# A change to a kernel

A Trainium2 kernel in Tile. Each change is traced through the code before it is run; then its result is given, and at the end why.

## The inputs

From the reference program:

~~~python
D_MODEL = 2048
BATCH = 1
SEQ = 512
DEPTH = 1
N_MIXERS = 4
D_FF = 4 * D_MODEL
NORM_EPS = 1e-6
FNET_GROUPS = 8
FNET_GC = D_MODEL // FNET_GROUPS
CONV_WIDTH = 31
GRID_W = 64
NA_HEADS = 16
NA_HEAD_DIM = D_MODEL // NA_HEADS
NA_WIN_H = 8
NA_WIN_W = 16
NA_QCOLS = 16
NA_KBAND = 2 * NA_WIN_W
S5_GC = 16
S5_GROUPS = D_MODEL // S5_GC
S5_STATE = 64
kernel_name = "hybrid_fnet_conformer_natten_s5_encoder"
~~~

The reference program's inputs, by name, type and shape:

~~~text
x: float32 [1, 512, 2048]
mix_norm: float32 [1, 2048]
fnet_w: float32 [1, 2048, 2048]
fnet_b: float32 [1, 2048]
conv_w_in: float32 [0, 2048, 4096]
conv_b_in: float32 [0, 4096]
conv_w_dw: float32 [0, 31, 2048]
conv_b_dw: float32 [0, 2048]
conv_ln_g: float32 [0, 2048]
conv_ln_b: float32 [0, 2048]
conv_w_out: float32 [0, 2048, 2048]
conv_b_out: float32 [0, 2048]
na_w_qkv: float32 [0, 2048, 6144]
na_q_gain: float32 [0, 128]
na_k_gain: float32 [0, 128]
na_rpb: float32 [0, 16, 15, 31]
na_w_o: float32 [0, 2048, 2048]
s5_w_in: float32 [0, 2048, 2048]
s5_a_re: float32 [0, 2, 128, 64]
s5_a_im: float32 [0, 2, 128, 64]
s5_log_dt: float32 [0, 2, 128]
s5_b_re: float32 [0, 2, 128, 64, 16]
s5_b_im: float32 [0, 2, 128, 64, 16]
s5_c_re: float32 [0, 2, 128, 16, 64]
s5_c_im: float32 [0, 2, 128, 16, 64]
s5_d: float32 [0, 128, 16]
s5_w_glu: float32 [0, 2048, 4096]
mlp_norm: float32 [1, 2048]
mlp_w1: float32 [1, 2048, 8192]
mlp_w2: float32 [1, 8192, 2048]
~~~

## The kernel

This version passes the check below.

~~~python
from contextlib import ExitStack
import numpy as np
import concourse.bass as bass
import concourse.tile as tile
from concourse import mybir
from concourse._compat import with_exitstack
F32 = mybir.dt.float32
F32R = mybir.dt.float32r
AF = mybir.ActivationFunctionType
ALU = mybir.AluOpType
P = 128
S = 512
D = 2048
DFF = 8192
G = 8
GC = D // G
EPS = 1e-6
NP = 258
NQ = 256
NT = P + 2 + P
NF = D // P
NE = 8
ZR = 40
AHEAD = 2
WARM = 10
WL0_AFTER = 11
FOLDS = (4, 5, 6, 7)
LOWS = (9, 9)
START = "zxc"
ADDED = (0, 1, 2)
SUM_AT = 5
HIGH0 = (6, 7)
SPLIT_WX = 11
X_COLS = 3
X_SPLIT = 5
HIGH1 = 2
LOW1 = (3, 3)
RAW_V = (0, 2, 4)
ORDERED = (mybir.EngineType.PE, mybir.EngineType.Activation, mybir.EngineType.DVE, mybir.EngineType.Pool)
NU = 64
BLK = 7 * 256
T1, T3, T2, T4, B11, B21, B22, B12 = range(8)
PRODUCTS = (("P1", 0, 0, B11), ("P2", 0, 1, B21), ("P4", 0, 2, T4), ("P6", 1, 2, T2), ("P7", 1, 0, T3), ("P5", 1, 1, T1), ("P3", 1, 3, B22))
ORTHO = 1.0 / float(np.sqrt(S * GC))
_A = np.arange(128)
_B = np.r_[128, 255:128:-1]
_GROUPS = np.arange(G)[:, None] * GC
_COLS = (_GROUPS[:, :, None] + np.stack([_A, _B])[None]).ravel()
_HALF = np.arange(128)
_FIRST = np.r_[_HALF, 128, 256 - _HALF[1:]]
_ORDER = np.r_[_FIRST, S - _FIRST[1:], 256]
_C1 = [("cc", P + 1), ("ss", P - 1)]
_C2 = [("tab", 4 * NT), ("zq", 1), ("sx", 1)]
_C3 = [("ex", G * P)]
def _offsets(parts):
    off, at = {}, 0
    for name, n in parts:
        off[name] = at
        at += n
    return off, at
def _constants():
    c = np.arange(P)
    odd = (c % 2).astype(np.float64)
    cc = np.cos(2 * np.pi * ((c[:, None] * c[None, :]) % GC) / GC)
    cc[0] = 1 - odd
    cc[:, 0] = 1 - odd
    ss = np.sin(2 * np.pi * ((c[:, None] * c[None, :]) % GC) / GC)
    c1 = [cc, odd[:, None], ss[:, 1:]]
    kp = np.r_[_HALF, 128, 0]
    kq = np.r_[128, _HALF[1:]]
    tabs = []
    for t in range(4):
        n = _ORDER.reshape(2, P, 2)[t // 2, :, t % 2, None]
        tabs += [np.cos(2 * np.pi * ((n * kp) % S) / S) * ORTHO, np.sin(2 * np.pi * ((n * kq) % S) / S) * ORTHO]
    zq = np.ones((P, 1))
    zq[0] = 0.0
    sx = np.where((np.arange(P)[:, None] % 16) < G, 1.0, -1.0)
    c2 = [*tabs, zq, sx]
    ex = np.zeros((P, G, P))
    for g in range(G):
        ex[g, g] = odd
        ex[32 + g, g] = odd
    c3 = [ex.reshape(P, G * P)]
    return [np.concatenate(v, 1).astype(np.float32) for v in ([np.eye(P)], c1, c2, c3)]
@with_exitstack
def fnet_mlp_kernel(ctx: ExitStack, tc, xt, xz, g2t, bt, wl, wx, w1, w2, c0, c1, c2, c3, act_d, out):
    nc = tc.nc
    small = ctx.enter_context(tc.tile_pool(name="small", bufs=1))
    wraw = ctx.enter_context(tc.tile_pool(name="wraw", bufs=2))
    wspl = ctx.enter_context(tc.tile_pool(name="wspl", bufs=2))
    tmp = ctx.enter_context(tc.tile_pool(name="tmp", bufs=1))
    mix = ctx.enter_context(tc.tile_pool(name="mix", bufs=2))
    ps = ctx.enter_context(tc.tile_pool(name="ps", bufs=8, space=bass.MemoryType.PSUM))
    keep = ctx.enter_context(tc.tile_pool(name="keep", bufs=1))
    def f32(t):
        return t.bitcast(F32)
    def bank():
        return ps.tile([P, 512], F32, name="ps")
    def load_w(src):
        raw = wraw.tile([P, D], F32, name="raw", tag="raw")
        nc.sync.dma_start(out=raw, in_=src)
        return raw
    def w_tiles():
        hi = wspl.tile([P, D], F32R, name="w_hi", tag="w_hi")
        lo = wspl.tile([P, D], F32R, name="w_lo", tag="w_lo")
        return hi, lo
    def split_w(raw, hi=None, lo=None):
        if hi is None:
            hi, lo = w_tiles()
        nc.scalar.copy(out=hi, in_=raw)
        nc.vector.tensor_tensor(out=lo, in0=raw, in1=f32(hi), op=ALU.subtract)
        return hi, lo
    def mm3(out_ps, l_hi, l_lo, r_hi, r_lo, start, stop):
        nc.tensor.matmul(out_ps, l_hi, r_hi, start=start, stop=False)
        nc.tensor.matmul(out_ps, l_hi, r_lo, start=False, stop=False)
        nc.tensor.matmul(out_ps, l_lo, r_hi, start=False, stop=stop)
    def rsqrt(v, r, y, t):
        nc.scalar.activation(out=t, in_=v, func=AF.Sqrt)
        nc.vector.reciprocal(out=y, in_=t)
        nc.vector.tensor_tensor(out=t, in0=y, in1=y, op=ALU.mult)
        nc.vector.tensor_tensor(out=t, in0=t, in1=v, op=ALU.mult)
        nc.vector.tensor_scalar(out=t, in0=t, scalar1=-0.5, scalar2=1.5, op0=ALU.mult, op1=ALU.add)
        nc.vector.tensor_tensor(out=r, in0=y, in1=t, op=ALU.mult)
        return r
    def in_program_order(first):
        info = mybir.DependencyInfo(mybir.DependencyClass.NoSync, mybir.DependencyReason.DATA)
        ahead = {}
        for ins in nc.cur_bb.bb.instructions[first:]:
            if ins.engine in ORDERED:
                if ins.engine in ahead:
                    tc.add_manual_dep(ins, ahead[ins.engine], info, reason="program order")
                ahead[ins.engine] = ins.name
    start = len(nc.cur_bb.bb.instructions)
    warm = small.tile([P, 1], F32, name="warm")
    nc.vector.memset(warm, 1.0)
    nc.scalar.activation(out=warm, in_=warm, func=AF.Sqrt)
    all_ones = small.tile([P, P], F32, name="all_ones")
    nc.vector.memset(all_ones, 1.0)
    idle_ps = bank()
    for _ in range(WARM):
        nc.tensor.matmul(idle_ps[:, :P], all_ones, all_ones, start=True, stop=True)
    sums = tmp.tile([P, D], F32, name="sums")
    c0_sb = small.tile([P, P + NF], F32, name="c0_sb")
    g2_sb = small.tile([P, NF], F32, name="g2_sb")
    b_sb = small.tile([P, NF], F32, name="b_sb")
    blk_a = ctx.enter_context(tc.tile_pool(name="blk_a", bufs=3, side="right"))
    def columns(n):
        t = blk_a.tile([P, 3602], F32R, name="cols", tag="blk_a")
        at = 0
        def take(w):
            nonlocal at
            at += w
            return t[:, at - w:at]
        return take
    take = [columns(i) for i in range(3)]
    p_hi = [take[0](NP) for g in range(G)]
    p_lo = [take[1](NP) for g in range(G)]
    qs = [take[g // 5](NQ) for g in range(15)] + [take[2](NQ)]
    q_hi, q_lo = qs[:G], qs[G:]
    xs = take[0](NP)
    wxs = take[2](D)
    ph = tc.alloc_tile_pool(name="ph", bufs=1, side="right")
    ph2 = tc.alloc_tile_pool(name="ph2", bufs=2, side="right")
    o1, n1 = _offsets(_C1)
    o2, n2 = _offsets(_C2)
    o3, n3 = _offsets(_C3)
    ident, g1_sb = c0_sb[:, :P], c0_sb[:, P:]
    c1_sb = ph.tile([P, n1], F32, name="c1_sb")
    c2_sb = ph.tile([P, n2], F32, name="c2_sb")
    ex_r = ph.tile([P, G * P], F32R, name="ex_r")
    x3 = [keep.tile([P, 3, S], F32, name="x3", tag="x3", bufs=5) for _ in range(5)]
    x1 = [x3[f // 3][:, f % 3] for f in range(NF - 1)] + [keep.tile([P, S], F32, name="x15", tag="x15")]
    xz_sb = ph.tile([P, 2 * S + 2], F32, name="xz_sb")
    z8 = ph.tile([P, S], F32R, name="z8")
    wx_raw = ph.tile([P, 256], F32, name="wx_raw")
    wx_hi = ph.tile([P, 256], F32R, name="wx_hi")
    wx_lo = ph.tile([P, 256], F32R, name="wx_lo")
    early_raw = []
    nc.sync.dma_start(out=c0_sb, in_=c0)
    nc.scalar.dma_start(out=x1[1], in_=xt[P:2 * P, :])
    for what in START:
        if what == "x":
            nc.sync.dma_start(out=x1[0], in_=xt[0:P, :])
        elif what == "z":
            nc.scalar.dma_start(out=xz_sb[0:ZR], in_=xz)
        elif what == "c":
            nc.sync.dma_start(out=c1_sb, in_=c1)
    for f in range(2, NF):
        nc.sync.dma_start(out=x1[f], in_=xt[f * P:(f + 1) * P, :])
        if f == WL0_AFTER:
            early_raw.append(load_w(wl[0]))
    nc.vector.memset(f32(ex_r), 0.0)
    nc.vector.memset(f32(z8), 0.0)
    nc.gpsimd.memset(f32(wxs), 0.0)
    nc.gpsimd.dma_start(out=ex_r[0:ZR], in_=c3[0:ZR, o3["ex"]:o3["ex"] + G * P])
    for t in [*p_hi, *p_lo, xs]:
        nc.gpsimd.memset(f32(t)[:, 257:NP], 0.0)
    nc.sync.dma_start(out=c2_sb, in_=c2)
    nc.sync.dma_start(out=wx_raw, in_=wx.rearrange("r (b c) -> (r b) c", b=8))
    early_raw.append(load_w(wl[1]))
    ccx = c1_sb[:, o1["cc"]:o1["cc"] + P + 1]
    ssx = c1_sb[:, o1["ss"]:o1["ss"] + P - 1]
    tab = c2_sb[:, o2["tab"]:o2["tab"] + 4 * NT]
    zq = c2_sb[:, o2["zq"]:o2["zq"] + 1]
    sx = c2_sb[:, o2["sx"]:o2["sx"] + 1]
    def chunk(v, t):
        return v.rearrange("p (h k q) -> p h q k", h=2, q=2)[:, t // 2, t % 2]
    H = D // 2
    raw = ph.tile([P, G, 4, 256], F32, name="raw")
    ms = ph.tile([P, 4, G], F32, name="ms")
    ones = ph.tile([P, 2], F32, name="ones")
    nc.vector.memset(ones, 1.0)
    nc.vector.memset(ms, 0.0)
    quads = [wspl.tile([P, D], F32, name=f"sq{i}", tag=("w_hi", "w_lo")[i]) for i in range(2)]
    added = [quads[i // 4][:, i % 4 * S:(i % 4 + 1) * S] for i in range(8)]
    def add_squares(g):
        if g in ADDED:
            i = 2 * ADDED.index(g)
            for k in (0, 1):
                if i + k:
                    nc.vector.tensor_tensor(out=added[0], in0=added[0], in1=added[i + k], op=ALU.add)
    def square_sums():
        vp = bank()[:, :8]
        for t in range(4):
            nc.tensor.matmul(vp[:, 2 * t:2 * t + 2], chunk(added[0], t), ones, start=True, stop=True)
        nc.vector.tensor_copy(out=ms[:, :, ADDED[0]], in_=vp.rearrange("p (t k) -> p t k", k=2)[:, :, 0])
    def transposes(g):
        if g in ADDED:
            return None
        tp = [bank(), bank()]
        for i in range(2):
            for t in range(4):
                o = (t % 2) * 256 + i * P
                nc.tensor.transpose(out=tp[t // 2][:, o:o + P], in_=chunk(x1[2 * g + i], t), identity=ident)
        return tp
    def squares(g, tp):
        if g in ADDED:
            i = 2 * ADDED.index(g)
            for k in (0, 1):
                nc.scalar.activation(out=added[i + k], in_=x1[2 * g + k], func=AF.Square)
            return
        for t in range(4):
            v = tp[t // 2][:, t % 2 * 256:t % 2 * 256 + 256]
            nc.scalar.activation(out=v, in_=v, func=AF.Square, accum_out=ms[:, t, g:g + 1])
    def fold_channels(g):
        xa, xb = x1[2 * g], x1[2 * g + 1]
        s = ph2.tile([P, S], F32, name="s", tag="s")
        ee = ph2.tile([P, S], F32, name="ee")
        oo = ph2.tile([P, S], F32, name="oo")
        ga = g1_sb[:, 2 * g:2 * g + 1]
        nc.scalar.mul(out=s, in_=xb, mul=g1_sb[:, 2 * g + 1:2 * g + 2])
        nc.vector.scalar_tensor_tensor(out=oo, in0=xa, scalar=ga, in1=s, op0=ALU.mult, op1=ALU.subtract)
        zeros = zero_rows() if g == 0 else iter([])
        next(zeros, None)
        nc.vector.scalar_tensor_tensor(out=ee, in0=xa, scalar=ga, in1=s, op0=ALU.mult, op1=ALU.add)
        next(zeros, None)
        return ee, oo
    def zero_rows():
        z0, z1 = xz_sb[0:ZR, 0:S], xz_sb[0:ZR, S:2 * S]
        nc.scalar.mul(out=z1, in_=z1, mul=xz_sb[0:ZR, 2 * S + 1:2 * S + 2])
        nc.vector.scalar_tensor_tensor(
            out=z0, in0=z0, scalar=xz_sb[0:ZR, 2 * S:2 * S + 1], in1=z1, op0=ALU.mult, op1=ALU.subtract
        )
        yield
        nc.scalar.copy(out=z8[0:ZR], in_=z0)
        nc.vector.tensor_tensor(out=z8[32:ZR], in0=z0[32:ZR], in1=f32(z8)[32:ZR], op=ALU.subtract)
        yield
    def channel_dft(g, ee, oo):
        banks = [bank(), bank()]
        for t in range(4):
            o = (t % 2) * 256 + P + 1
            nc.tensor.matmul(banks[t // 2][:, o:o + P - 1], chunk(oo, t), ssx, start=True, stop=True)
        yield
        for t in range(4):
            o = (t % 2) * 256
            pb = banks[t // 2]
            nc.tensor.matmul(pb[:, o:o + P + 1], chunk(ee, t), ccx, start=True, stop=False)
            nc.tensor.matmul(pb[:, o:o + P], chunk(z8, t), ex_r[:, g * P:(g + 1) * P], start=False, stop=True)
        yield banks
    def keep_raw(g, banks):
        for h in range(2):
            copy = nc.vector.tensor_copy if h == 0 and g in RAW_V else nc.scalar.copy
            copy(out=raw[:, g, 2 * h:2 * h + 2], in_=banks[h].rearrange("p (t k) -> p t k", t=2))
    def split_wx():
        nc.scalar.copy(out=wx_hi, in_=wx_raw)
        nc.vector.tensor_tensor(out=wx_lo, in0=wx_raw, in1=f32(wx_hi), op=ALU.subtract)
        for o, part in ((0, wx_hi), (32, wx_hi), (64, wx_lo)):
            nc.gpsimd.dma_start(out=wxs[o:o + 2 * G].rearrange("r (b c) -> r b c", b=8), in_=part)
    def scale_tables():
        mv = ph.tile([P, 4], F32, name="mv")
        nc.vector.reduce_sum(out=mv, in_=ms, axis=mybir.AxisListType.X)
        nc.vector.tensor_scalar(out=mv, in0=mv, scalar1=1.0 / D, scalar2=EPS, op0=ALU.mult, op1=ALU.add)
        r1 = rsqrt(mv, *(ph.tile([P, 4], F32, name=f"{v}1") for v in ("r", "y", "t")))
        for t in (1, 0, 2, 3):
            ts = tab[:, t * NT:(t + 1) * NT]
            if t % 3:
                nc.vector.tensor_scalar(out=ts, in0=ts, scalar1=r1[:, t:t + 1], scalar2=None, op0=ALU.mult)
            else:
                nc.scalar.mul(out=ts, in_=ts, mul=r1[:, t:t + 1])
    def parity_products(lhs, lo, width):
        bk = bank()
        outs = bk[:, 0:width], bk[:, width:2 * width]
        for odd in (1, 0):
            for t in (odd, 3 - odd):
                nc.tensor.matmul(outs[odd], lhs(t), tab[:, t * NT + lo:t * NT + lo + width], start=t < 2, stop=t >= 2)
        return outs
    def cos_columns(even, odd, tag="ee"):
        full = ph2.tile([P, NP], F32, name="full", tag=tag)
        nc.vector.tensor_tensor(out=full[:, 0:P], in0=even[:, 0:P], in1=odd[:, 0:P], op=ALU.add)
        nc.vector.tensor_tensor(out=full[:, P + 1:256], in0=even[:, 1:P], in1=odd[:, 1:P], op=ALU.subtract)
        nc.vector.tensor_tensor(
            out=full[:, P:257:P], in0=even[:, P:P + 2], in1=odd[:, P:P + 2], op=ALU.subtract
        )
        return full[:, :257]
    def sin_columns(even, odd):
        full = ph2.tile([P, NP], F32, name="full", tag="oo")
        nc.vector.tensor_tensor(out=full[:, 0:P], in0=odd, in1=even, op=ALU.add)
        nc.vector.tensor_tensor(out=full[:, P:256], in0=odd, in1=even, op=ALU.subtract)
        return full[:, :256]
    def odd_columns(odd_ps):
        odd = ph2.tile([P, P + 2], F32, name="odd", tag="odd", bufs=4)[:, :odd_ps.shape[1]]
        nc.scalar.copy(out=odd, in_=odd_ps)
        return odd
    def position_dft(g):
        cp = parity_products(lambda t: raw[:, g, t, 0:P], 0, P + 2)
        sp = parity_products(lambda t: raw[:, g, t, P:], P + 2, P)
        return cp, sp
    def position_columns(cp, sp):
        c_odd, s_odd = odd_columns(cp[1]), odd_columns(sp[1])
        return cos_columns(cp[0], c_odd), sin_columns(sp[0], s_odd)
    def position_split(g, fp, fq):
        nc.scalar.copy(out=p_hi[g][:, :257], in_=fp)
        nc.scalar.mul(out=q_hi[g], in_=fq, mul=zq)
        nc.vector.tensor_tensor(out=p_lo[g][:, :257], in0=fp, in1=f32(p_hi[g])[:, :257], op=ALU.subtract)
        nc.vector.scalar_tensor_tensor(out=q_lo[g], in0=fq, scalar=zq, in1=f32(q_hi[g]), op0=ALU.mult, op1=ALU.subtract)
    def fold_parts(raw_w, n):
        fw = sums[:, n % 2 * H:(n % 2 + 1) * H]
        nc.vector.tensor_tensor(out=fw, in0=raw_w[:, :H], in1=raw_w[:, H:], op=ALU.add)
        yield
        nc.vector.tensor_tensor(out=raw_w[:, :H], in0=raw_w[:, :H], in1=raw_w[:, H:], op=ALU.subtract)
        yield fw, raw_w[:, :H]
    def fold(f):
        if f < NF:
            return list(fold_parts(load_w(wl[f]), f))[1]
        return None
    def split_high(hi, src, parts=(0, 1)):
        w = src[0].shape[1]
        for i in parts:
            nc.scalar.copy(out=hi[:, i * w:(i + 1) * w], in_=src[i])
    def split_low(src, hi, lo, i):
        w = src[0].shape[1]
        cs = slice(i * w, (i + 1) * w)
        nc.vector.tensor_tensor(out=lo[:, cs], in0=src[i], in1=f32(hi[:, cs]), op=ALU.subtract)
    channels = {}
    pending = {}
    folded = {}
    w_split = {}
    folds = [fold_parts(v, n) for n, v in enumerate(early_raw)]
    def fold_step(i):
        v = next(folds[i // 2])
        if i % 2:
            folded[i // 2] = v
    def fillers(g):
        if g == SPLIT_WX:
            split_wx()
        for i in range(4):
            if g == FOLDS[i]:
                fold_step(i)
        if g == HIGH0[0]:
            w_split[0] = w_tiles()
        for i in range(2):
            if g == HIGH0[i]:
                split_high(w_split[0][0], folded[0], (i,))
        for i in range(2):
            if g == LOWS[i]:
                split_low(folded[0], *w_split[0], i)
    channels[0] = fold_channels(0)
    tps = {0: transposes(0)}
    dft0 = channel_dft(0, *channels.pop(0))
    next(dft0)
    tps[1] = transposes(1)
    for g in range(G):
        if g and g + 1 < G:
            tps[g + 1] = transposes(g + 1)
        if g + 1 < G:
            channels[g + 1] = fold_channels(g + 1)
        squares(g, tps.pop(g))
        if g == G - 1:
            scale_tables()
        if g >= AHEAD:
            keep_raw(g - AHEAD, pending.pop(g - AHEAD))
        add_squares(g)
        if g == SUM_AT and ADDED:
            square_sums()
        *_, pending[g] = dft0 if g == 0 else channel_dft(g, *channels.pop(g))
        fillers(g)
    fillers(8)
    for g in sorted(pending)[:-1]:
        keep_raw(g, pending.pop(g))
    fillers(9)
    banks_f = (bank(), bank())
    def linear_p(f, gs, mp):
        hi, lo = w_split[f]
        for g in gs:
            cs = slice(g * P, (g + 1) * P)
            mm3(mp[:, :NP], hi[:, cs], lo[:, cs], p_hi[g], p_lo[g], g == 0, False)
    def linear_x(f, mp):
        nc.tensor.matmul(mp[:, :NP], wxs[:, f * P:(f + 1) * P], xs, start=False, stop=True)
    def linear_q(f, gs, mq):
        hi, lo = w_split[f]
        for g in gs:
            cs = slice(H + g * P, H + (g + 1) * P)
            mm3(mq[:, :NQ], hi[:, cs], lo[:, cs], q_hi[g], q_lo[g], g == 0, g == G - 1)
    mp, mq = banks_f
    xcol = ph.tile([P, 4, 16, G], F32, name="xcol")
    src = raw[:, :, :, P].rearrange("p g t -> p t g").unsqueeze(2)
    pend = {g: position_dft(g) for g in range(2)}
    cols = {}
    for g in range(G + 1):
        if g < G:
            cols[g] = position_columns(*pend.pop(g))
        if g == 0:
            keep_raw(G - 1, pending.pop(G - 1))
            nc.vector.tensor_copy(out=xcol, in_=src.broadcast_to([P, 4, 16, G]))
        fillers(g + 10)
        if g == HIGH1:
            w_split[1] = w_tiles()
            split_high(w_split[1][0], folded[1], (0,))
        if g == HIGH1 + 1:
            split_high(w_split[1][0], folded[1], (1,))
        for i in range(2):
            if g == LOW1[i]:
                split_low(folded[1], *w_split[1], i)
        if g:
            position_split(g - 1, *cols.pop(g - 1))
        if g == X_COLS:
            full = cos_columns(even, odd_columns(odd), "s")
        if g == X_SPLIT:
            nc.scalar.mul(out=xs[:, :257], in_=full, mul=sx)
            nc.vector.scalar_tensor_tensor(
                out=xs[32:64, :257], in0=full[32:64], scalar=sx[32:64], in1=f32(xs)[32:64, :257], op0=ALU.mult, op1=ALU.subtract
            )
        if g + 2 < G:
            pend[g + 2] = position_dft(g + 2)
        if g == 0:
            even, odd = parity_products(lambda t: xcol[:, t].rearrange("p a b -> p (a b)"), 0, P + 2)
        if g:
            linear_p(0, [g - 1], mp)
            linear_q(0, [g - 1], mq)
        if g == G:
            linear_x(0, mp)
    nc.sync.dma_start(out=g2_sb, in_=g2t)
    nc.sync.dma_start(out=b_sb, in_=bt)
    ph2.release()
    ph.release()
    blk_b = ctx.enter_context(tc.tile_pool(name="blk_b", bufs=5, side="right"))
    def block(i):
        return (blk_a if i % 8 < 3 else blk_b).tile(
            [P, 2 * BLK], F32R, name="blk", tag="blk_a" if i % 8 < 3 else "blk_b"
        )
    total = bank()
    half = [None] * 9
    pairs = [None] * 8
    def squares_at(f):
        return half[min(f // 2, 6)][:, 2 * (f % 2):2 * (f % 2) + 2]
    def half_scaled(f):
        if f % 2 == 0:
            half[f // 2] = mix.tile([P, 8, 256], F32, name="halves", tag="mix")
        to = half[f // 2][:, B11:B12 + 1:B12 - B11] if f % 2 == 0 else half[f // 2][:, B21:B22 + 1]
        nc.scalar.mul(out=to, in_=x1[f].rearrange("p (t k) -> p t k", t=2), mul=g2_sb[:, f:f + 1])
    def square(f):
        nc.scalar.activation(out=squares_at(f), in_=x1[f].rearrange("p (t k) -> p t k", t=2), func=AF.Square)
    def add_square(f):
        nc.tensor.matmul(total, all_ones, squares_at(f), start=f == 0, stop=f == NF - 1)
    def sub(out, a, b):
        return nc.vector.tensor_tensor(out=out, in0=a, in1=b, op=ALU.subtract)
    def add(out, a, b):
        return nc.vector.tensor_tensor(out=out, in0=a, in1=b, op=ALU.add)
    def combine(t, made):
        w = t.shape[2]
        sub(made[:, T1:T3 + 1], t[:, B12].unsqueeze(1).broadcast_to([P, 2, w]), t[:, B11:B22 + 1:2])
        sub(made[:, T2], t[:, B11], made[:, T3])
        sub(made[:, T4], t[:, B21], made[:, T2])
    def make_pair(i):
        t = half[i]
        combine(t, t)
        pairs[i] = block(i + 3)
        hi, lo = (pairs[i][:, k * BLK:(k + 1) * BLK] for k in range(2))
        src = t[:, :B12].rearrange("p s k -> p (s k)")
        nc.scalar.copy(out=hi, in_=src)
        sub(lo, src, f32(hi))
    def evacuate(f, mp, mq):
        bf = b_sb[:, f:f + 1]
        xx = x1[f]
        both = bass.AP(tensor=mp.tensor, offset=mp.offset, ap=[mp.ap[0], (1, 2), (1, 256)])
        xv = xx.rearrange("p (t k) -> p t k", t=2)
        yield nc.vector.scalar_tensor_tensor(out=xv, in0=both, scalar=bf, in1=xv, op0=ALU.add, op1=ALU.add)
        yield nc.vector.tensor_tensor(out=xx[:, 1:256], in0=xx[:, 1:256], in1=mq[:, 1:256], op=ALU.subtract)
        yield nc.vector.tensor_tensor(out=xx[:, 256:511], in0=xx[:, 256:511], in1=mq[:, 1:256], op=ALU.add)
    raws = {}
    quads_of = {}
    def load_unit(n):
        if n < NU:
            raws[n] = load_w(w1[n])
    def prepare(n):
        if n >= NU:
            return
        r = raws.pop(n).rearrange("p (s k) -> p s k", s=4)
        c = sums.rearrange("p (s k) -> p s k", s=4)
        hi = [keep.tile([P, 3, S], F32R, name="a_hi", tag="x3", bufs=5), wspl.tile([P, 4, S], F32R, name="b_hi", tag="w_hi")]
        lo = [keep.tile([P, 3, S], F32R, name="a_lo", tag="x3", bufs=5), wspl.tile([P, 4, S], F32R, name="b_lo", tag="w_lo")]
        nc.scalar.copy(out=hi[0], in_=r[:, :3])
        sub(c[:, 0], r[:, 3], r[:, 0])
        add(c[:, 2], c[:, 0], r[:, 2])
        add(c[:, 1], r[:, 3], r[:, 2])
        sub(c[:, 3], r[:, 1], c[:, 2])
        yield
        nc.scalar.copy(out=hi[1], in_=c)
        sub(lo[0], r[:, :3], f32(hi[0]))
        sub(lo[1], c, f32(hi[1]))
        quads_of[n] = hi, lo
        yield
    def multiply(n, banks):
        hi, lo = quads_of.pop(n)
        u = n % 4
        for name, part, slot, mov in PRODUCTS:
            if u == 0:
                banks[name] = bank()
            for v in range(2):
                out_ps = banks[name][:, v * 256:(v + 1) * 256]
                for k in range(2):
                    cs = slice((2 * k + v) * P, (2 * k + v + 1) * P)
                    w_hi, w_lo = hi[part][:, slot, cs], lo[part][:, slot, cs]
                    b = pairs[2 * u + k]
                    m_hi, m_lo = b[:, mov * 256:(mov + 1) * 256], b[:, BLK + mov * 256:BLK + (mov + 1) * 256]
                    first, end = u == 0 and k == 0, u == 3 and k == 1
                    for i, (w, m) in enumerate(((w_hi, m_hi), (w_hi, m_lo), (w_lo, m_hi))):
                        nc.tensor.matmul(
                            out_ps, w, m, start=first and v == 0 and i == 0, stop=end and v == 1 and i == 2, skip_group_check=True
                        )
    def first_copy(banks, act):
        nc.scalar.copy(out=act[:, 0], in_=banks["P1"])
    def gather(banks, act):
        c11, c21, c22, c12 = (act[:, i] for i in range(4))
        add(c12, banks["P6"], c11)
        add(c11, banks["P2"], c11)
        add(c22, banks["P7"], c12)
        add(c21, banks["P4"], c22)
        add(c12, banks["P5"], c12)
        add(c22, banks["P5"], c22)
        add(c12, banks["P3"], c12)
    def activate(p, act, r2):
        for h in range(2):
            v = act[:, 2 * h:2 * h + 2].rearrange("p s (t k) -> p (s t) k", t=2)
            rr = r2[:, h * 256:(h + 1) * 256].unsqueeze(1).broadcast_to([P, 4, 256])
            nc.vector.scalar_tensor_tensor(out=v, in0=v, scalar=0.0, in1=rr, op0=ALU.max, op1=ALU.mult)
        nc.scalar.activation(out=act, in_=act, func=AF.Square)
        nc.scalar.dma_start(out=act_d[p].rearrange("p (s k) -> p s k", s=4), in_=act)
    folded[2] = fold(2)
    for f in range(NF):
        if f:
            mp, mq = bank(), bank()
            gs = range(G)
            linear_p(f, gs, mp)
            linear_x(f, mp)
            linear_q(f, gs, mq)
            add_square(f - 1)
        n = f + 2
        if n < NF:
            w_split[n] = w_tiles()
            split_high(w_split[n][0], folded[n])
        if f == NF - 1:
            unit = prepare(0)
            next(unit)
            next(unit)
        ev = evacuate(f, mp, mq)
        for i in range(2):
            next(ev)
            if n < NF:
                split_low(folded[n], *w_split[n], i)
        for _ in ev:
            pass
        if f < 14:
            half_scaled(f)
        square(f)
        nc.sync.dma_start(out=out[f * P:(f + 1) * P, :], in_=x1[f])
        if f + 3 < NF:
            folded[f + 3] = fold(f + 3)
        if f % 2 == 0 and 2 <= f < 12:
            make_pair(f // 2 - 1)
        if f == NF - 3:
            load_unit(0)
            load_unit(1)
    add_square(NF - 1)
    load_unit(2)
    def norm_scale():
        yt = mix.tile([P, 4, S], F32, name="yt", tag="mix")
        nc.vector.tensor_scalar(out=yt[:, 3], in0=total, scalar1=1.0 / D, scalar2=EPS, op0=ALU.mult, op1=ALU.add)
        return rsqrt(yt[:, 3], keep.tile([P, S], F32, name="r2", tag="x15"), yt[:, 1], yt[:, 2])
    loaded = {}
    ready = {}
    def load_act(p, t=None):
        if p < 16:
            loaded[p] = mix.tile([P, 4, S], F32, name="a_raw", tag="mix") if t is None else t
            nc.scalar.dma_start(out=loaded[p], in_=act_d[p].rearrange("p (s k) -> p s k", s=4))
    def split_act(p):
        if p >= 16:
            return
        src = loaded.pop(p)
        hi, lo = (block(2 * p + k + 3)[:, :4 * S].rearrange("p (s k) -> p s k", s=4) for k in range(2))
        nc.scalar.copy(out=hi, in_=src)
        sub(lo, src, f32(hi))
        ready[p] = hi, lo
    def positions(t, k):
        v = k % 2 * 256
        return t[:, 0:4:3, v:v + 256] if k < 2 else t[:, 1:3, v:v + 256]
    split2 = {}
    NG = 64
    def load2(m):
        if m < NG:
            raws[m] = load_w(w2[m])
    def prepare2(m):
        if m < NG:
            split2[m] = split_w(raws.pop(m))
    banks, act = {}, None
    done = None
    for n in range(NU):
        p, u = divmod(n, 4)
        if n:
            load_unit(n + 2)
        if n == NU - 2:
            load2(0)
        if n == NU - 1:
            load2(1)
            load_act(0, mix.tile([P, 4, S], F32, name="a_raw", tag="mix"))
            load_act(1, sums.rearrange("p (s k) -> p s k", s=4))
        unit = prepare(n + 1)
        next(unit, None)
        multiply(n, banks)
        if u == 3:
            act = mix.tile([P, 4, S], F32, name="act", tag="mix")
            first_copy(banks, act)
        next(unit, None)
        if n == 0:
            make_pair(5)
            half_scaled(14)
            half_scaled(15)
        if n == 1:
            make_pair(6)
            make_pair(7)
        if n == 2:
            r2 = norm_scale()
        if n == NU - 1:
            prepare2(0)
            split_act(0)
            split_act(1)
        if u == 0 and done:
            activate(*done, r2)
            done = None
        if u == 3:
            gather(banks, act)
            done = p, act
    activate(*done, r2)
    for m in range(NG):
        e, dp = divmod(m, 8)
        load2(m + 2)
        if dp in (0, 2):
            load_act(2 * e + 2 + dp // 2)
        prepare2(m + 1)
        if dp in (4, 6):
            split_act(2 * e + 2 + dp // 2 - 2)
        hi, lo = split2.pop(m)
        yp = [bank(), bank()]
        last = m == NG - 1
        order = [(k, u) for u in range(2) for k in range(8)] if last else [(k, u) for k in range(8) for u in range(2)]
        for k, u in order:
            cs = slice(k * 256 + u * P, k * 256 + (u + 1) * P)
            a_hi, a_lo = (positions(t, k % 4) for t in ready[2 * e + k // 4])
            mm3(yp[u], hi[:, cs], lo[:, cs], a_hi, a_lo, k == 0, k == 7)
        ys = keep.tile([P, 3, S], F32, name="ys", tag="x3", bufs=5)
        for u in range(2):
            nc.scalar.copy(out=ys[:, u], in_=yp[u])
            if last:
                nc.gpsimd.dma_start(out=out[(2 * dp + u) * P:(2 * dp + u + 1) * P, :], in_=ys[:, u], accum_op=ALU.add)
        if not last:
            to = out[2 * dp * P:(2 * dp + 2) * P, :].rearrange("(u p) s -> p u s", p=P)
            nc.gpsimd.dma_start(out=to, in_=ys[:, :2], accum_op=ALU.add)
    in_program_order(start)
def _quads(w):
    q = w.reshape(4, 2, 2, P, 16, 2, 2, P).transpose(4, 0, 3, 5, 2, 1, 6, 7)
    q = np.stack([q[:, :, :, 0, 0], q[:, :, :, 0, 1], q[:, :, :, 1, 1], q[:, :, :, 1, 0]], 3)
    return q.reshape(NU, P, D)
def kernel(**inputs):
    import concourse.bacc as bacc
    from concourse.bass_utils import run_bass_kernel_spmd
    x = np.asarray(inputs["x"])[0]
    wf = np.asarray(inputs["fnet_w"])[0][:, _COLS]
    w1 = np.asarray(inputs["mlp_w1"])[0][_COLS]
    w2 = np.asarray(inputs["mlp_w2"])[0][:, _COLS]
    g1 = np.asarray(inputs["mix_norm"])[0]
    xt = x.T[:, _ORDER]
    wf4 = wf.reshape(G, GC, NF, P)
    c0, c1, c2, c3 = _constants()
    xz = np.zeros((ZR, 2 * S + 2), x.dtype)
    for o in (0, 32):
        xz[o:o + G] = np.concatenate([xt[0::GC], xt[128::GC], g1[0::GC, None], g1[128::GC, None]], 1)
    arrays = {
        "xt": xt[_COLS],
        "xz": xz,
        "g2t": np.asarray(inputs["mlp_norm"])[0][_COLS].reshape(NF, P).T,
        "bt": np.asarray(inputs["fnet_b"])[0][_COLS].reshape(NF, P).T,
        "wl": np.stack([wf4[:, _A], wf4[:, _B]]).transpose(3, 2, 0, 1, 4).reshape(NF, P, D),
        "wx": np.concatenate([wf[0::GC], wf[128::GC]]),
        "w1": _quads(w1),
        "w2": w2.reshape(NE, 8, P, 8, 256).transpose(0, 3, 2, 1, 4).reshape(NE * 8, P, D),
        "c0": np.concatenate([c0, g1[_COLS].reshape(NF, P).T], 1),
        "c1": c1,
        "c2": c2,
        "c3": c3,
    }
    arrays = {f"in_{k}": np.ascontiguousarray(v) for k, v in arrays.items()}
    nc = bacc.Bacc("TRN2", target_bir_lowering=False, num_devices=1, dynamic_dma_scratch_size=4096)
    args = [
        nc.dram_tensor(k, v.shape, mybir.dt.from_np(v.dtype), kind="ExternalInput").ap()
        for k, v in arrays.items()
    ]
    args.append(nc.dram_tensor("act_d", (16, P, D), F32).ap())
    args.append(nc.dram_tensor("out_0", (D, S), F32, kind="ExternalOutput").ap())
    with tile.TileContext(nc) as tc:
        fnet_mlp_kernel(tc, *args)
    res = run_bass_kernel_spmd(nc, [arrays], core_ids=[0]).results[0]["out_0"]
    full = np.empty((S, D), np.float32)
    full[np.ix_(_ORDER, _COLS)] = res.T
    return full[None]
~~~

## The check

Each version is built for the chip and then run in the instruction-level simulator with its race detector on. The run must end, and the outputs must be finite and agree with the reference within bounds. A version can fail by a data race, a semaphore race, a deadlock, NaN or inf, wrong values, a read of memory that it has not written, or a refusal by the build. The simulator fills memory that was never written with NaN and refuses most reads of bytes that still belong to an earlier tile. Tile gives a tile its slot at its first write; tiles of one tag take their slots in the order in which the code first writes them, while other ready work may be reordered; a deadlock over slots is found when the kernel is built.

## Change 1, to the kernel above

~~~diff
--- before.py
+++ after.py
@@ -39,7 +39,7 @@
 ORDERED = (mybir.EngineType.PE, mybir.EngineType.Activation, mybir.EngineType.DVE, mybir.EngineType.Pool)
 NU = 64
 BLK = 7 * 256
-T1, T3, T2, T4, B11, B21, B22, B12 = range(8)
+T1, T3, B11, T4, T2, B21, B22, B12 = range(8)
 PRODUCTS = (("P1", 0, 0, B11), ("P2", 0, 1, B21), ("P4", 0, 2, T4), ("P6", 1, 2, T2), ("P7", 1, 0, T3), ("P5", 1, 1, T1), ("P3", 1, 3, B22))
 ORTHO = 1.0 / float(np.sqrt(S * GC))
 _A = np.arange(128)
@@ -459,36 +459,48 @@
             [P, 2 * BLK], F32R, name="blk", tag="blk_a" if i % 8 < 3 else "blk_b"
         )
     total = bank()
-    half = [None] * 9
     pairs = [None] * 8
-    def squares_at(f):
-        return half[min(f // 2, 6)][:, 2 * (f % 2):2 * (f % 2) + 2]
-    def half_scaled(f):
+    sq = [None] * NF
+    def square(f):
+        if f % 4 == 0:
+            tile4 = mix.tile([P, 4, S], F32, name="sq", tag="mix")
+            sq[f:f + 4] = [tile4[:, i] for i in range(4)]
+        nc.scalar.activation(out=sq[f], in_=x1[f], func=AF.Square)
+    def add_square(f):
+        for t in range(4):
+            nc.tensor.matmul(
+                total[:, 2 * t:2 * t + 2], sq[f][:, t * P:(t + 1) * P], all_ones[:, :2],
+                start=f == 0 and t == 0, stop=f == NF - 1 and t == 3, skip_group_check=True,
+            )
+    def split_pos(f):
         if f % 2 == 0:
-            half[f // 2] = mix.tile([P, 8, 256], F32, name="halves", tag="mix")
-        to = half[f // 2][:, B11:B12 + 1:B12 - B11] if f % 2 == 0 else half[f // 2][:, B21:B22 + 1]
-        nc.scalar.mul(out=to, in_=x1[f].rearrange("p (t k) -> p t k", t=2), mul=g2_sb[:, f:f + 1])
-    def square(f):
-        nc.scalar.activation(out=squares_at(f), in_=x1[f].rearrange("p (t k) -> p t k", t=2), func=AF.Square)
-    def add_square(f):
-        nc.tensor.matmul(total, all_ones, squares_at(f), start=f == 0, stop=f == NF - 1)
+            pairs[f // 2] = block(f // 2 + 3)
+        o = (B21 if f % 2 else B11) * 256
+        hi, lo = (pairs[f // 2][:, k * BLK + o:k * BLK + o + S] for k in range(2))
+        nc.scalar.mul(out=hi, in_=x1[f], mul=g2_sb[:, f:f + 1])
+        yield
+        nc.vector.scalar_tensor_tensor(out=lo, in0=x1[f], scalar=g2_sb[:, f:f + 1], in1=f32(hi), op0=ALU.mult, op1=ALU.subtract)
+        yield
     def sub(out, a, b):
         return nc.vector.tensor_tensor(out=out, in0=a, in1=b, op=ALU.subtract)
     def add(out, a, b):
         return nc.vector.tensor_tensor(out=out, in0=a, in1=b, op=ALU.add)
-    def combine(t, made):
-        w = t.shape[2]
-        sub(made[:, T1:T3 + 1], t[:, B12].unsqueeze(1).broadcast_to([P, 2, w]), t[:, B11:B22 + 1:2])
-        sub(made[:, T2], t[:, B11], made[:, T3])
-        sub(made[:, T4], t[:, B21], made[:, T2])
+    def combined(t):
+        return t[:, :6].rearrange("p (a b) k -> p a (b k)", a=2)[:, :, :S]
     def make_pair(i):
-        t = half[i]
-        combine(t, t)
-        pairs[i] = block(i + 3)
-        hi, lo = (pairs[i][:, k * BLK:(k + 1) * BLK] for k in range(2))
-        src = t[:, :B12].rearrange("p s k -> p (s k)")
-        nc.scalar.copy(out=hi, in_=src)
-        sub(lo, src, f32(hi))
+        t = mix.tile([P, 8, 256], F32, name="halves", tag="mix")
+        for f in (2 * i, 2 * i + 1):
+            to = t[:, B21:B22 + 1] if f % 2 else t[:, B11:B12 + 1:B12 - B11]
+            nc.scalar.mul(out=to, in_=x1[f].rearrange("p (t k) -> p t k", t=2), mul=g2_sb[:, f:f + 1])
+        sub(t[:, T1:T3 + 1], t[:, B12].unsqueeze(1).broadcast_to([P, 2, 256]), t[:, B11:B22 + 1:B22 - B11])
+        sub(t[:, T2], t[:, B11], t[:, T3])
+        sub(t[:, T4], t[:, B21], t[:, T2])
+        hi, lo = (combined(pairs[i][:, k * BLK:(k + 1) * BLK].rearrange("p (s k) -> p s k", k=256)) for k in range(2))
+        yield
+        nc.scalar.copy(out=hi, in_=combined(t))
+        yield
+        sub(lo, combined(t), f32(hi))
+        yield
     def evacuate(f, mp, mq):
         bf = b_sb[:, f:f + 1]
         xx = x1[f]
@@ -505,6 +517,9 @@
     def prepare(n):
         if n >= NU:
             return
+        if n < 4:
+            quads_of[n] = split_w(raws.pop(n))
+            return
         r = raws.pop(n).rearrange("p (s k) -> p s k", s=4)
         c = sums.rearrange("p (s k) -> p s k", s=4)
         hi = [keep.tile([P, 3, S], F32R, name="a_hi", tag="x3", bufs=5), wspl.tile([P, 4, S], F32R, name="b_hi", tag="w_hi")]
@@ -520,6 +535,21 @@
         sub(lo[1], c, f32(hi[1]))
         quads_of[n] = hi, lo
         yield
+    def multiply_plain(n, banks):
+        hi, lo = quads_of.pop(n)
+        for i, parts in enumerate(((0, 1), (3, 2))):
+            for v in range(2):
+                if n == 0:
+                    banks[i, v] = bank()
+                for k in range(2):
+                    for j, part in enumerate(parts):
+                        o = part * S + (2 * k + v) * P
+                        b = pairs[2 * n + k]
+                        at = (B21 if j else B11) * 256
+                        mm3(
+                            banks[i, v], hi[:, o:o + P], lo[:, o:o + P], b[:, at:at + S], b[:, BLK + at:BLK + at + S],
+                            n == 0 and k == 0 and j == 0, n == 3 and k == 1 and j == 1,
+                        )
     def multiply(n, banks):
         hi, lo = quads_of.pop(n)
         u = n % 4
@@ -549,8 +579,15 @@
         add(c12, banks["P5"], c12)
         add(c22, banks["P5"], c22)
         add(c12, banks["P3"], c12)
+    def gather_plain(banks, act, r2):
+        for i in range(2):
+            for v in range(2):
+                o = v * 256
+                to = act[:, 1:3, o:o + 256] if i else act[:, 0:4:3, o:o + 256]
+                two = [t.rearrange("p (t k) -> p t k", t=2) for t in (banks[i, v], r2)]
+                nc.vector.scalar_tensor_tensor(out=to, in0=two[0], scalar=0.0, in1=two[1], op0=ALU.max, op1=ALU.mult)
     def activate(p, act, r2):
-        for h in range(2):
+        for h in range(2 if p else 0):
             v = act[:, 2 * h:2 * h + 2].rearrange("p s (t k) -> p (s t) k", t=2)
             rr = r2[:, h * 256:(h + 1) * 256].unsqueeze(1).broadcast_to([P, 4, 256])
             nc.vector.scalar_tensor_tensor(out=v, in0=v, scalar=0.0, in1=rr, op0=ALU.max, op1=ALU.mult)
@@ -564,15 +601,14 @@
             linear_p(f, gs, mp)
             linear_x(f, mp)
             linear_q(f, gs, mq)
-            add_square(f - 1)
+        if f > 1:
+            add_square(f - 2)
         n = f + 2
         if n < NF:
             w_split[n] = w_tiles()
             split_high(w_split[n][0], folded[n])
         if f == NF - 1:
-            unit = prepare(0)
-            next(unit)
-            next(unit)
+            list(prepare(0))
         ev = evacuate(f, mp, mq)
         for i in range(2):
             next(ev)
@@ -580,23 +616,35 @@
                 split_low(folded[n], *w_split[n], i)
         for _ in ev:
             pass
-        if f < 14:
-            half_scaled(f)
+        pos = split_pos(f)
+        next(pos)
         square(f)
         nc.sync.dma_start(out=out[f * P:(f + 1) * P, :], in_=x1[f])
         if f + 3 < NF:
             folded[f + 3] = fold(f + 3)
-        if f % 2 == 0 and 2 <= f < 12:
-            make_pair(f // 2 - 1)
+        next(pos)
         if f == NF - 3:
             load_unit(0)
             load_unit(1)
+    add_square(NF - 2)
     add_square(NF - 1)
     load_unit(2)
     def norm_scale():
-        yt = mix.tile([P, 4, S], F32, name="yt", tag="mix")
-        nc.vector.tensor_scalar(out=yt[:, 3], in0=total, scalar1=1.0 / D, scalar2=EPS, op0=ALU.mult, op1=ALU.add)
-        return rsqrt(yt[:, 3], keep.tile([P, S], F32, name="r2", tag="x15"), yt[:, 1], yt[:, 2])
+        v, r, y, t = (small.tile([P, 4], F32, name=f"n{i}") for i in range(4))
+        nc.vector.tensor_scalar(
+            out=v, in0=total[:, 0:8:2], scalar1=1.0 / D, scalar2=EPS, op0=ALU.mult, op1=ALU.add
+        )
+        rsqrt(v, r, y, t)
+        wide = sums[:, :S]
+        nc.scalar.copy(out=wide.rearrange("p (t k) -> p t k", t=4), in_=r.unsqueeze(2).broadcast_to([P, 4, P]))
+        yield
+        across = bank()
+        for i in range(4):
+            cs = slice(i * P, (i + 1) * P)
+            nc.tensor.matmul(across[:, cs], wide[:, cs], ident, start=True, stop=True)
+        r2 = keep.tile([P, S], F32, name="r2")
+        nc.scalar.copy(out=r2, in_=across)
+        yield r2
     loaded = {}
     ready = {}
     def load_act(p, t=None):
@@ -624,6 +672,7 @@
             split2[m] = split_w(raws.pop(m))
     banks, act = {}, None
     done = None
+    norm = norm_scale()
     for n in range(NU):
         p, u = divmod(n, 4)
         if n:
@@ -636,20 +685,21 @@
             load_act(1, sums.rearrange("p (s k) -> p s k", s=4))
         unit = prepare(n + 1)
         next(unit, None)
-        multiply(n, banks)
-        if u == 3:
+        if p:
+            multiply(n, banks)
+        else:
+            multiply_plain(n, banks)
+        if p and u == 3:
             act = mix.tile([P, 4, S], F32, name="act", tag="mix")
             first_copy(banks, act)
         next(unit, None)
         if n == 0:
-            make_pair(5)
-            half_scaled(14)
-            half_scaled(15)
+            next(norm)
         if n == 1:
-            make_pair(6)
-            make_pair(7)
-        if n == 2:
-            r2 = norm_scale()
+            r2 = next(norm)
+        if not p:
+            for _ in zip(make_pair(2 * n), make_pair(2 * n + 1)):
+                pass
         if n == NU - 1:
             prepare2(0)
             split_act(0)
@@ -658,7 +708,11 @@
             activate(*done, r2)
             done = None
         if u == 3:
-            gather(banks, act)
+            if p:
+                gather(banks, act)
+            else:
+                act = mix.tile([P, 4, S], F32, name="act", tag="mix")
+                gather_plain(banks, act, r2)
             done = p, act
     activate(*done, r2)
     for m in range(NG):
~~~

### Trace

Step 1, the hunks in order.
- Constants: the slots become T1=0, T3=1, B11=2, T4=3, T2=4, B21=5, B22=6, B12=7.
- `half`, `squares_at`, `half_scaled` and `combine` go. `square` now writes `sq` tiles (tag "mix", four rows per tile), and `add_square` writes columns 0..7 of `total`.
- `split_pos(f)` is new. It takes `pairs[f // 2] = block(f // 2 + 3)` and writes hi and lo at once (tags "blk_a"/"blk_b").
- `make_pair` becomes a three-yield generator on a "mix" tile, writing slots 0, 1, 3, 4 of a pair.
- `prepare` for n<4 uses `split_w`; `multiply_plain` and `gather_plain` serve p=0 with four banks.
- In the f loop, `add_square` lags by two and `split_pos` runs every trip.
- `norm_scale` becomes a generator: four [P,4] tiles in `small`, a new `r2` tile in `keep`, one bank `across`.
- The n loop runs the plain path for p=0 and calls `make_pair` at n=0..3.

Step 2, slot arithmetic. Even f writes `o = B11 * 256` = 512..1023, slots 2 and 3. Odd f writes 1280..1791, slots 5 and 6, and BLK = 1792, so the write ends at the block edge. `t[:, B11:B12 + 1:B12 - B11]` is 2:8:5, slots 2 and 7. `t[:, B11:B22 + 1:B22 - B11]` is 2:7:4, slots 2 and 6. T1 = B12-B11, T3 = B12-B22, T2 = B11-T3 and T4 = B21-T2 are the old formulas. `combined` takes groups 0..2 and 3..5 and keeps the first 512 of each: slots 0, 1, 3, 4. Slots 2, 5, 6 keep what `split_pos` wrote. Every `mov` in PRODUCTS is at most 6. The values agree.

Step 3, does the plain product index the weights properly? `_quads` stacks (i,a) = (0,0), (0,1), (1,1), (1,0). The pairs `((0, 1), (3, 2))` therefore give a=0 then a=1 for each i, and a=0 meets B11 (even f), a=1 meets B21 (odd f). `o = part * S + (2 * k + v) * P` follows the k, v order. For n=0, pairs 0 and 1; for n=3, pairs 6 and 7. Start falls on n=0,k=0,j=0 and stop on n=3,k=1,j=1, with one bank per (i,v), so no other group's clear touches it. `gather_plain` puts i=0 in slots 0,3 and i=1 in 1,2, as `positions` reads them. `activate` skips its loop for p=0, so scaling happens once.

Step 4, the norm. `add_square` uses start only at f=0,t=0; that clears the bits of the whole bank. The other three t at f=0 find clear bits and overwrite, as the Trainium skill's PSUM page describes for groups with disjoint columns. The result is a sum per position on partitions; `wide` repeats r along the free axis and the matmul with `ident` yields r by position on every partition. The two `next(norm)` calls at n=0 and n=1 precede `gather_plain` at n=3.

Step 5, space, since `r2` adds 2048 bytes and n0..n3 128. Per partition, late phase: small 1248+128 = 1376; wraw 16384; wspl 32768; tmp 8192; mix 16384; keep 30720+2048+2048 = 34816; blk_a 3 x 14432 = 43296; blk_b 5 x 14336 = 71680. Sum 224896. The active size is 229376, and less the scratch of 4096 named in `kernel` it is 225280. The margin is at most 384 bytes: tight, but it fits unless an unprinted reservation takes more. The earlier ph plus ph2 phase totals about 68096, less than blk_b.

Step 6, "mix" with two slots. `sq` tiles start at f=0, 4, 8, 12. The one at f=8 needs the first released, whose last reader is `add_square(3)`, issued at f=5. The halves at n=0 follow `add_square(15)`. `zip` gives both generators three nexts, which completes each. At n=3 `act` takes a slot after `sub(lo, combined(t), ...)`. No cycle here.

Step 7, tag "x3". `prepare(4)` at n=3 takes two slots, x1[0..5], whose last new readers are `make_pair(0)` to `make_pair(2)` at n=0 and 1. `prepare(5)` takes x1[6..11], read by n=2. `prepare(6)` takes x1[12..14], read at n=3. All earlier in program order.

Step 8, where do the pair blocks get their slots? `block(i)` picks `blk_a if i % 8 < 3 else blk_b`. In `split_pos`, f=0 gives block(3), f=2 block(4), up to f=8 giving block(7): five tiles in blk_b, which has bufs=5. f=10 gives block(8), and 8 % 8 = 0, so it is a blk_a tile; f=12 gives block(9) and f=14 block(10), also blk_a.

Step 9, are blk_a's slots free at f=10? The pool has bufs=3 and one tag, and `take = [columns(i) for i in range(3)]` made three tiles with it. `p_hi` and `xs` lie in take[0], `p_lo` in take[1], `wxs` in take[2], with the q columns spread over them. `linear_p`, `linear_x` and `linear_q` read these on every trip from f=1 to f=15. So each of the three tiles keeps its slot until the matmuls of f=15. In the old code pairs 5, 6, 7 were built by `make_pair(5)` at n=0 and `make_pair(6)`, `make_pair(7)` at n=1, after those reads.

Step 10, can f=15 be reached while the f=10 write waits? The write is `nc.scalar.mul(out=hi, in_=x1[f], ...)` on ScalarE. `in_program_order(start)` chains every Activation instruction to the one before it. At f=11 `split_high(w_split[13][0], folded[13])` is a ScalarE copy later in that chain; at f=13 the same is true for w_split[15]. The matmuls of f=13 read w_split[13], and those of f=15 read w_split[15]. So the slot waits for PE at f=15, PE at f=15 waits for ScalarE copies, and those copies wait behind the instruction that needs the slot. The cycle closes. No other freeing path exists: all three tiles have readers at f=15, and PE is itself held in program order.

Step 11, PSUM in passing. The plain path holds four banks, `total` and `across` at most; the last three of the seven product banks at n=4 wait for `gather_plain` at n=3, which comes earlier on VectorE. No fault.

Step 12, weighing. The arithmetic of the new path holds, and space fits narrowly. The slot cycle on "blk_a" at `split_pos(10)` does not depend on timing: program order is fixed on ScalarE and PE. The forecast is a deadlock over slots, found while the kernel is built. The remaining doubt is whether the 384-byte margin is eaten by something unprinted, which would make it a space refusal instead.

Verdict before the run: it deadlocks (chance of passing: 3 in 100).

### Result

The version deadlocked.

~~~text
DeadlockException: Deadlock detected!
Tile blk_1490 (needed by I-1491, InstActivation from kernel.py::480) is waiting for a slot of tag 'blk_a' of pool 'blk_a' (bufs=3); all of that tag's slots are held by cols_100, cols_101, cols_99.
Tile raw_1640 (needed by I-1641, InstDMACopy from kernel.py::101) is waiting for a slot of tag 'raw' (without tag= or offset=, a tile's tag is its name) of pool 'wraw' (bufs=2); all of that tag's slots are held by raw_1494, raw_1566.
If the tiles on a line above must be live at the same time, raise bufs= for their tag or give some of them another tag.
  line 783, in kernel: with tile.TileContext(nc) as tc:
~~~

## Trying a fix

Steps 8 to 10 found this: blk_1490 is the block(8) that split_pos(10) writes by the ScalarE multiply, while cols_99, cols_100 and cols_101 fill bufs=3 of 'blk_a'. The line for raw_1640 is likely a consequence. A repair can place pairs 5 to 7 behind the f=15 matmuls.

~~~diff
--- before.py
+++ after.py
@@ -617,14 +617,16 @@
         for _ in ev:
             pass
-        pos = split_pos(f)
-        next(pos)
+        pos = split_pos(f) if f < 10 else iter(())
+        next(pos, None)
         square(f)
         nc.sync.dma_start(out=out[f * P:(f + 1) * P, :], in_=x1[f])
         if f + 3 < NF:
             folded[f + 3] = fold(f + 3)
-        next(pos)
+        next(pos, None)
         if f == NF - 3:
             load_unit(0)
             load_unit(1)
+    for f in range(10, NF):
+        list(split_pos(f))
     add_square(NF - 2)
     add_square(NF - 1)
~~~

Five pairs still go straight into blk_b; pairs 5 to 7 are written once every reader of the three cols tiles has been issued. Their x1 rows stay live until make_pair at n=2 and n=3, and the first product that needs pair 5 is at n=2. No tile is added. The remaining risk is a fault the deadlock hid, chiefly the 384-byte space margin of step 5 or an access the race detector rejects. Chance of passing: 84 in 100.

The patched version passed the check.

The pass confirms that the slot cycle is gone and that no second fault stopped the check; the patched version was not run on a chip. The patch cures the fault. It gives up the immediate write of pairs 5 to 7, so f=10 to 15 no longer split inside their own trips, while the rest of the change stays. A later place, before `multiply_plain` at n=2, would serve pair 5 as well. The margin of at most 384 bytes held.

## Why change 1 failed

The rule is Tile's: a tile gets its slot at its first write, as "The check" states, and a tag has only as many slots as `bufs`. When all of them are held, a first write must therefore not stand, in an engine's fixed order, ahead of work without which none of the holders can be released.

In the passing kernel these pairs used the same `block(i + 3)`, but `make_pair(5)` ran at n=0 and pairs 6 and 7 followed at n=1, after all column reads.

On a chip. The build stops while the instructions are being ordered, so no program exists and nothing reaches a chip.

The trace in hindsight. Steps 8 to 10 decided it, and the message bears them out. The waiting raw tile, which step 10 does not mention, is likely a consequence.

Step 6 is false in "`zip` gives both generators three nexts, which completes each": `zip` calls the first a fourth time, and the second stays suspended at its last yield. No work is lost, since nothing follows that yield.

The sum in step 5 recounts to 224896, leaving at most 384 bytes. Its doubt about an unprinted reservation is settled: the patched version allocates the same tiles and passed.

To carry over. When a tile's first write moves earlier in a kernel that fixes each engine's program order, work out which pool and tag each index selects, and check that a slot is free at that point, or that at least one holder can be released: its last readers must neither be queued behind that write nor depend on an instruction that is.
